# A change to a kernel

A Trainium2 kernel in Tile for eight cores. Each change is traced through the code before it is run; then its result is given, and at the end why.

## The inputs

From the reference program:

~~~python
D_MODEL = 1024
BATCH = 1
SEQ = 512
DEPTH = 2
N_A_LAYERS = DEPTH // 2
N_B_LAYERS = DEPTH - N_A_LAYERS
D_SSM = D_MODEL
SSM_GROUP = 16
N_GROUPS = D_SSM // SSM_GROUP
STATE = 64
N_HEADS = 16
HEAD_DIM = 64
D_ATT = N_HEADS * HEAD_DIM
D_FF = 2816
CONV_W = 3
Q_BLOCK = 128
EPS = 1e-6
DT_MIN = 1e-3
DT_MAX = 1e-1
kernel_name = "yoco_s5_stickbreaking_convffn"
_drawn_inputs = setup_float32
def setup_float32(seed: int = 0) -> dict:
    key = jax.random.key(0)
    ks = jax.random.split(key, 24)
    f32 = jnp.float32
    nrm = lambda k, shape, s: jax.random.normal(k, shape, f32) * s
    n_idx = jnp.arange(STATE, dtype=f32)
    return {
        "x": jax.random.normal(ks[0], (BATCH, SEQ, D_MODEL), f32),
        "norm_mix": 1.0 + nrm(ks[1], (DEPTH, D_MODEL), 0.02),
        "norm_ffn": 1.0 + nrm(ks[2], (DEPTH, D_MODEL), 0.02),
        "norm_kv": 1.0 + nrm(ks[3], (D_MODEL,), 0.02),
        "norm_final": 1.0 + nrm(ks[4], (D_MODEL,), 0.02),
        "ssm_w_in": nrm(ks[5], (N_A_LAYERS, D_MODEL, D_SSM), D_MODEL ** -0.5),
        "ssm_a_re": -0.5 * jnp.exp(nrm(ks[6], (N_A_LAYERS, N_GROUPS, STATE), 0.05)),
        "ssm_a_im": math.pi * n_idx + nrm(ks[7], (N_A_LAYERS, N_GROUPS, STATE), 0.01),
        "ssm_log_dt": jax.random.uniform(ks[8], (N_A_LAYERS, N_GROUPS), f32,
                                         minval=math.log(DT_MIN), maxval=math.log(DT_MAX)),
        "ssm_b_re": nrm(ks[9], (N_A_LAYERS, N_GROUPS, STATE, SSM_GROUP), (2 * SSM_GROUP) ** -0.5),
        "ssm_b_im": nrm(ks[10], (N_A_LAYERS, N_GROUPS, STATE, SSM_GROUP), (2 * SSM_GROUP) ** -0.5),
        "ssm_c_re": nrm(ks[11], (N_A_LAYERS, N_GROUPS, SSM_GROUP, STATE), (2 * STATE) ** -0.5),
        "ssm_c_im": nrm(ks[12], (N_A_LAYERS, N_GROUPS, SSM_GROUP, STATE), (2 * STATE) ** -0.5),
        "ssm_d": nrm(ks[13], (N_A_LAYERS, N_GROUPS, SSM_GROUP), 1.0),
        "ssm_w_glu": nrm(ks[14], (N_A_LAYERS, D_SSM, 2 * D_MODEL), D_SSM ** -0.5),
        "kv_w": nrm(ks[15], (D_MODEL, 2 * D_ATT), D_MODEL ** -0.5),
        "attn_w_q": nrm(ks[16], (N_B_LAYERS, D_MODEL, D_ATT), D_MODEL ** -0.5),
        "attn_w_o": nrm(ks[17], (N_B_LAYERS, D_ATT, D_MODEL), D_ATT ** -0.5),
        "ffn_w_up": nrm(ks[18], (DEPTH, D_MODEL, 2 * D_FF), D_MODEL ** -0.5),
        "ffn_conv_w": nrm(ks[19], (DEPTH, CONV_W, 1, D_FF), CONV_W ** -0.5),
        "ffn_conv_b": nrm(ks[20], (DEPTH, D_FF), 0.01),
        "ffn_w_down": nrm(ks[21], (DEPTH, D_FF, D_MODEL), D_FF ** -0.5),
    }
def setup_float32(seed=0):
    import zlib
    import numpy as np
    out = dict(_drawn_inputs(seed))
    spreads = {}
    factors = {'norm_mix': 5.397,
     'norm_ffn': 2.792,
     'norm_kv': 5.365,
     'norm_final': 2.871,
     'ssm_a_re': 8.0,
     'ssm_b_re': 3.203,
     'ssm_b_im': 3.168,
     'ssm_c_re': 3.215,
     'ssm_c_im': 3.161,
     'ffn_conv_b': 8.0}
    for name, (base, spread) in spreads.items():
        noise = np.random.default_rng([zlib.crc32(name.encode()), seed]).standard_normal(out[name].shape)
        drawn = base * np.exp(spread * noise) if base else spread * noise
        out[name] = __import__('jax').numpy.asarray(drawn.astype(out[name].dtype))
    for name, factor in factors.items():
        out[name] = (out[name] * factor).astype(out[name].dtype)
    return out
def setup_inputs():
    return {k: jnp.asarray(v).astype(jnp.bfloat16) for k, v in setup_float32(0).items()}
~~~

## The kernel

This version passes the check below. Parts that the changes do not touch are left out, as marked.

~~~python
import math
from contextlib import ExitStack
import numpy as np
import concourse.bass as bass
from concourse import mybir
G8 = [list(range(8))]
ACT = mybir.ActivationFunctionType
ALU = mybir.AluOpType
BF = mybir.dt.bfloat16
F32 = mybir.dt.float32
HF = mybir.dt.float16
AX8 = ("core_a", "core_b", "hbm")
TWO_PI = 6.2831845
MAGIC = 12582912.0
def input_shard_spec():
    return {
        "ssm_w_in": (None, None, AX8),
        "ssm_a_re": (None, AX8, None),
        "ssm_a_im": (None, AX8, None),
        "ssm_log_dt": (None, AX8),
        "ssm_b_re": (None, AX8, None, None),
        "ssm_b_im": (None, AX8, None, None),
# ... lines 23 to 30 left out
def _consts():
    p = np.arange(128)
    ident = np.eye(128)
    bmask = (p[:, None] // 16 == p[None, :] // 16).astype(np.float32)
# ... lines 35 to 44 left out
    kv = np.tile(np.arange(9)[None, :], (128, 1))
    cv = np.tile((8 * np.arange(64))[None, :], (128, 1))
# ... lines 47 to 52 left out
def kernel(tc, ins, outs):
# ... lines 54 to 58 left out
    NF = f32_np.shape[1]
    pid = nc.sync.partition_id()
    with tc.sbuf_pool(name="sb", bufs=1) as sb:
        def T(shape, dt, name, tag=None, bufs=1):
            if tag is None:
                return sb.tile(shape, dt, name=name)
            return sb.tile(shape, dt, name=name, tag=tag, bufs=bufs)
        ET = mybir.EngineType
        cur = [None, None]
        stack = ExitStack()
        def scratch(name, engines=()):
            stack.close()
            if name:
                cur[0] = stack.enter_context(tc.sbuf_pool(name=name, bufs=1, reuse_waits="tile"))
                cur[1] = stack.enter_context(tc.psum_pool(name="p" + name, bufs=1, reuse_waits="tile"))
                stack.enter_context(tc.manual_schedule(engines=set(engines)))
        scratch("sc1", (ET.Pool, ET.SP, ET.PE, ET.DVE, ET.Activation))
        def S(shape, dt, name, tag=None, bufs=1):
            if tag is None:
                return cur[0].tile(shape, dt, name=name)
            return cur[0].tile(shape, dt, name=name, tag=tag, bufs=bufs)
        def PS(tag, shape=(128, 512), dt=F32, bufs=None):
            return cur[1].tile(list(shape), dt, name=tag, tag=tag, bufs=bufs or {"mm": 6, "acc": 2, "tr": 2, "b4": 1}[tag])
        V, A, P, TE, SY = nc.vector, nc.scalar, nc.gpsimd, nc.tensor, nc.sync
        cf = T([128, NF], F32, "cf")
# ... lines 84 to 86 left out
        rowsA, rowsN, rowsB = T([16, 128], BF, "rowsA"), T([16, 128], BF, "rowsN"), T([24, 128], BF, "rowsB")
        bst = T([128, 2, 8, 16], BF, "bst")
        cnat = T([128, 192], BF, "cnat")
        win = T([128, 8, 128], BF, "win")
        dcol = T([128, 1], BF, "dcol")
        crow = T([8, 352], BF, "crow")
        wglu = T([128, 8, 2048], BF, "wglu")
        xr = [T([128, 256], BF, f"xr{h}") for h in range(2)]
# ... lines 95 to 99 left out
        gfin = T([128, 256], BF, "gfin")
        warm = T([128, 1], F32, "warm")
        V.memset(warm[:], 0.0)
        CA = [S([128, 9, 4, 48], HF, f"CA{i}") for i in range(2)]
        mm_ = [S([128, 8, 64], HF, f"m{i}") for i in range(2)]
        rho = S([128, 8, 32], F32, "rho")
        V.memset(rho[:, :, 0:1], 0.0)
        for i in range(2):
            V.memset(CA[i][:, :, :, 16:32], 0.0)
            V.memset(mm_[i][:, :, 0:1], 0.0)
        A.dma_start(out=rowsA[0:8, :], in_=ins["ssm_a_re"][0].unsqueeze(1).to_broadcast([8, 2, 64]))
        A.dma_start(out=rowsA[8:16, :], in_=ins["ssm_a_im"][0].unsqueeze(1).to_broadcast([8, 2, 64]))
        A.activation(warm[:], warm[:], ACT.Exp)
        P.dma_start(out=cb[:, 0:384], in_=b16_d[:, 0:384])
        P.dma_start(out=ldt[:], in_=ins["ssm_log_dt"][:, :].to_broadcast([128, 8]))
        for h in range(2):
            SY.dma_start(out=x0[32 * h:32 * h + 32, :], in_=ins["x"][0, bass.ds(pid * 32 + 256 * h, 32), :])
        P.dma_start(out=cf[:, 0:79], in_=f32_d[:, 0:79])
        P.dma_start(out=rowsN[:], in_=ins["norm_mix"].rearrange("l (k c) -> (l k) c", c=128))
        bre = ins["ssm_b_re"][0].rearrange("g p h -> p g h")
        bim = ins["ssm_b_im"][0].rearrange("g p h -> p g h")
        P.dma_start(out=cnat[:, 0:64], in_=ins["ssm_c_re"][0].rearrange("g h p -> (g h) p"))
        P.dma_start(out=cnat[:, 64:128], in_=ins["ssm_c_im"][0].rearrange("g h p -> (g h) p"))
        SY.dma_start(out=bst[0:64, 0], in_=bre)
        SY.dma_start(out=bst[64:128, 0], in_=bim)
        SY.dma_start(out=bst[0:64, 1], in_=bim)
        SY.dma_start(out=bst[64:128, 1], in_=bre)
        wsrc = ins["ssm_w_in"][0].rearrange("(k p) c -> p k c", p=128)
        for k in range(0, 8, 4):
            SY.dma_start(out=win[:, k:k + 4, :], in_=wsrc[:, k:k + 4, :])
        SY.dma_start(out=dcol[:], in_=ins["ssm_d"][0].rearrange("g h -> (g h)").unsqueeze(1))
        def load_glu(k, c, n):
            return SY.dma_start(out=wglu[:, k, c:c + n], in_=ins["ssm_w_glu"][0, 128 * k:128 * k + 128, c:c + n])
        for k in range(2):
            load_glu(k, 0, 1024)
        def load_rest(gate):
            d = SY.dma_start(out=rowsB[0:16, :], in_=ins["norm_ffn"].rearrange("l (k c) -> (l k) c", c=128))
            tc.add_manual_dep(d.ins, gate, mybir.DependencyInfo(mybir.DependencyClass.Sync, mybir.DependencyReason.DATA), reason="after the first gather")
            SY.dma_start(out=rowsB[16:24, :], in_=ins["norm_kv"].rearrange("(k c) -> k c", c=128))
            SY.dma_start(out=crow[0:6, :], in_=ins["ffn_conv_w"].rearrange("l t o c -> (l t o) c"))
            SY.dma_start(out=crow[6:8, :], in_=ins["ffn_conv_b"][:, :])
            for k in range(2, 8):
                load_glu(k, 0, 512)
                load_glu(k, 512, 512)
            for k in range(8):
                load_glu(k, 1024, 512)
                load_glu(k, 1536, 512)
                if k == 3:
                    SY.dma_start(out=cf[:, 79:207], in_=f32_d[:, 79:207])
                    for h in range(2):
                        for j in range(4):
                            SY.dma_start(out=xr[h][32 * j:32 * j + 32, :],
                                         in_=ins["x"][0, bass.ds(pid * 32 + 256 * h, 32), 256 * j:256 * j + 256])
            def load_ffn(l):
                src = ins["ffn_w_up"][l].rearrange("(k p) c -> p k c", p=128)
                for k in range(8):
                    SY.dma_start(out=wup[l][:, k, 0, :], in_=src[:, k, bass.ds(pid * 352, 352)])
                    SY.dma_start(out=wup[l][:, k, 1, :], in_=src[:, k, bass.ds(pid * 352 + 2816, 352)])
                for i in range(3):
                    n = 128 if i < 2 else 96
                    for c in range(0, 1024, 512):
                        SY.dma_start(out=wdn[l][0:n, i, c:c + 512], in_=ins["ffn_w_down"][l, 128 * i:128 * i + n, c:c + 512])
            load_ffn(0)
            kvs = ins["kv_w"].rearrange("(k p) c -> p k c", p=128)
            qsrc = ins["attn_w_q"][0].rearrange("(k p) c -> p k c", p=128)
            for k in range(0, 8, 2):
                SY.dma_start(out=wq[:, k:k + 2, :], in_=qsrc[:, k:k + 2, :])
                SY.dma_start(out=wkv[:, k:k + 2, 0, :], in_=kvs[:, k:k + 2, bass.ds(pid * 128, 128)])
                SY.dma_start(out=wkv[:, k:k + 2, 1, :], in_=kvs[:, k:k + 2, bass.ds(pid * 128 + 1024, 128)])
            SY.dma_start(out=cb[:, 384:896], in_=b16_d[:, 384:896])
            for k in range(8):
                for c in range(0, 1024, 512):
                    SY.dma_start(out=wo[:, k, c:c + 512], in_=ins["attn_w_o"][0, 128 * k:128 * k + 128, c:c + 512])
            load_ffn(1)
            for j in range(4):
                SY.dma_start(out=gfin[32 * j:32 * j + 32, :],
                             in_=ins["norm_final"][256 * j:256 * j + 256].unsqueeze(0).to_broadcast([32, 256]))
        ident, bmask, perm, tri, mones, cmask, bneg = (cb[:, 128 * i:128 * i + 128] for i in range(7))
        kvec, cvec, sel32 = cf[:, 0:9], cf[:, 9:73], cf[:, 79:207]
        sgn, nsgn, mev, mod_, hpi, mhalf = (cf[:, 73 + i:74 + i] for i in range(6))
        def allgather(src, name, n, tag=None, dt=HF, stream=None):
            dst = S([128, 8, n], dt, name, tag, 3)
            with tc.collective(replica_groups=G8, shared_outs=[dst[:]], sems=1, stream=stream) as cc:
                inc = cc.remote_dma_broadcast_einops(dst[:], src, remote_sem=cc.sems[0], repeat="R p f -> S p R f")
                cc.wait_inc(cc.sems[0], inc, acquire=[dst[:]])
            return dst
        def alltoall(src, shape, pattern, name, sizes=None, tag=None, stream=None):
            dst = S(shape, HF, name, tag, 2)
            with tc.collective(replica_groups=G8, shared_outs=[dst[:]], sems=1, stream=stream) as cc:
                inc = cc.remote_dma_broadcast_einops(dst[:], src, remote_sem=cc.sems[0], rearrange=pattern, sizes=sizes)
                cc.wait_inc(cc.sems[0], inc, acquire=[dst[:]])
            return dst
        R, RN = T([128, 16], F32, "R"), T([128, 16], F32, "RN")
# ... lines 193 to 195 left out
        are, aim = R[:, 0:8], R[:, 8:16]
# ... lines 197 to 201 left out
        def late_rows():
# ... lines 203 to 210 left out
            V.tensor_copy(cwt[0:96, 2, :], pt[0:96, 16:24])
        def heat(n, tag="tr"):
            wt = PS(tag)
            for _ in range(n):
                TE.matmul(wt[:, 0:384], ident, cb[:, 0:384], start=True, stop=True)
# ... lines 216 to 221 left out
        dt_ = S([128, 8], F32, "dt_")
        A.activation(dt_[:], ldt[:], ACT.Exp)
        ar, th = S([128, 8], F32, "ar"), S([128, 8], F32, "th")
        V.scalar_tensor_tensor(th[:], aim, 1.0 / (2 * math.pi), dt_[:], op0=ALU.mult, op1=ALU.mult)
        V.tensor_tensor(ar[:], are, dt_[:], ALU.mult)
        shk, shc = [128, 9, 8], [128, 8, 64]
        angk, rdk, mag = (S(shk, F32, n) for n in ("angk", "rdk", "mag"))
        angc, rdc = S(shc, F32, "angc"), S(shc, F32, "rdc")
        kb = kvec.unsqueeze(2).to_broadcast(shk)
        V.tensor_tensor(mag[:], ar[:].unsqueeze(1).to_broadcast(shk), kb, ALU.mult)
        A.activation(mag[:], mag[:], ACT.Exp)
        V.tensor_tensor(angk[:], th[:].unsqueeze(1).to_broadcast(shk), kb, ALU.mult)
        V.tensor_scalar(rdk[:], angk[:], MAGIC, MAGIC, op0=ALU.add, op1=ALU.subtract)
        V.tensor_tensor(angk[:], angk[:], rdk[:], ALU.subtract)
        ss0, jk0 = S([64, 4], F32, "ss0"), S([64, 1024], F32, "jk0")
        A.activation(jk0[:, 0:512], x0[:, 0:512], ACT.Square, accum_out=ss0[:, 0:1])
        V.tensor_tensor_reduce(jk0[:, 512:1024], x0[:, 512:1024], x0[:, 512:1024], 1.0, 1024e-6, ALU.mult, ALU.add, ss0[:, 1:2])
        V.tensor_scalar(ss0[:, 2:3], ss0[:, 0:1], ss0[:, 1:2], 1.0 / 1024, op0=ALU.add, op1=ALU.mult)
        P.tensor_tensor(ss0[:, 3:4], ss0[:, 2:3], mhalf[0:64], ALU.pow)
        rs0 = ss0[:, 3:4]
        def cos_sin(ang, shape, name):
            cs = S([shape[0], 2] + shape[1:], F32, "cs" + name)
            ab = S(shape, F32, "ab" + name)
            A.activation(cs[:, 1], ang[:], ACT.Sin, scale=TWO_PI)
            A.activation(ab[:], ang[:], ACT.Abs)
            A.activation(cs[:, 0], ab[:], ACT.Sin, scale=-TWO_PI, bias=hpi)
            return cs
        csk = cos_sin(angk, shk, "k")
        V.tensor_tensor(angc[:], th[:].unsqueeze(2).to_broadcast(shc), cvec.unsqueeze(1).to_broadcast(shc), ALU.mult)
        h0 = T([64, 1024], HF, "h0")
        V.tensor_scalar(h0[:], x0[:], rs0, None, op0=ALU.mult)
        pt = PS("tr", (128, 1024), HF)
        for b in range(8):
            TE.transpose(pt[:, 64 * b:64 * b + 64], h0[:, 128 * b:128 * b + 128], ident[0:64, 0:64])
        prn = PS("acc")
        TE.matmul(prn[:, 0:16], rowsN[:, :], ident[0:16, 0:16], start=True, stop=True)
        V.tensor_copy(RN[:], prn[:, 0:16])
        V.tensor_copy(cnat[:, 128:192], cnat[:, 0:64])
        ptc = PS("tr")
        for v in range(2):
            TE.matmul(ptc[:, 128 * v:128 * v + 128], cnat[:, 64 * v:64 * v + 128], ident, start=True, stop=True, skip_group_check=True)
        h0T = [T([128, 8, 32], HF, f"h0T{h}") for h in range(2)]
        h0g = [S([128, 8, 256], HF, f"h0g{h}") for h in range(2)]
        for h in range(2):
            gate = V.tensor_tensor(h0T[h][:], pt[:, 0:512].rearrange("p (b h t) -> p h b t", b=8, h=2)[:, h],
                                   g_nm0.unsqueeze(2).to_broadcast([128, 8, 32]), ALU.mult)
        with tc.collective(replica_groups=G8, shared_outs=[h0g[0][:], h0g[1][:]], sems=2) as cc:
            incs = [cc.remote_dma_broadcast_einops(h0g[h][:], h0T[h][:].rearrange("p k t -> p (k t)"), remote_sem=cc.sems[h],
                                                   repeat="R p f -> S p R f") for h in range(2)]
            for h in range(2):
                cc.wait_inc(cc.sems[h], incs[h], acquire=[h0g[h][:]])
        load_rest(gate.ins.name)
        ARI, ARh, ARx = S([128, 2, 9, 8], F32, "ARI"), S([128, 2, 9, 8], HF, "ARh"), S([128, 2, 8, 8, 16], HF, "ARx")
        V.tensor_tensor(ARI[:], csk[:], mag[:].unsqueeze(1).to_broadcast([128, 2, 9, 8]), ALU.mult)
        V.tensor_copy(ARh[:], ARI[:])
        XYc = S([128, 2, 8, 16], HF, "XYc")
        A.activation(XYc[:, 0].rearrange("p g h -> p (g h)"), ptc[:, 0:128], ACT.Copy, scale=sgn)
        A.mul(XYc[:, 1].rearrange("p g h -> p (g h)"), ptc[:, 128:256], -1.0)
        for v in range(2):
            A.copy(ARx[:, v], ARI[:, v, 0:8, :].unsqueeze(3).to_broadcast([128, 8, 8, 16]))
        V.tensor_scalar(am[:, 0], ARI[:, 0, 1, :], 1.0, None, op0=ALU.subtract)
        V.tensor_copy(am[:, 1], ARI[:, 1, 1, :])
        V.tensor_tensor(p1[:], am[:], are.unsqueeze(1).to_broadcast([128, 2, 8]), ALU.mult)
        V.tensor_tensor(p2[:], am[:], aim.unsqueeze(1).to_broadcast([128, 2, 8]), ALU.mult)
        V.tensor_tensor(f_[:, 0], p1[:, 0], p2[:, 1], ALU.add)
        V.tensor_tensor(f_[:, 1], p1[:, 1], p2[:, 0], ALU.subtract)
        V.tensor_tensor(f_[:], f_[:], den[:].unsqueeze(1).to_broadcast([128, 2, 8]), ALU.mult)
        V.tensor_scalar(bst[:, 1], bst[:, 1], nsgn, None, op0=ALU.mult)
        m1, m2 = (S([128, 2, 8, 16], F32, f"bm{i}") for i in range(2))
        XY = S([128, 2, 8, 16], HF, "XY")
        for mt, v in ((m1, 0), (m2, 1)):
            V.tensor_tensor(mt[:], bst[:], f_[:, v, :].unsqueeze(1).unsqueeze(3).to_broadcast([128, 2, 8, 16]), ALU.mult)
        V.tensor_tensor(XY[:, 0], m1[:, 0], m2[:, 1], ALU.add)
        V.tensor_tensor(XY[:, 1], m1[:, 1], m2[:, 0], ALU.subtract)
        def ks(a, k):
            return a.unsqueeze(1).to_broadcast([128, k, 8, 16])
        def kg(v, k):
            return ARh[:, v, 0:k, :].unsqueeze(3).to_broadcast([128, k, 8, 16])
        c1, c2 = S([128, 9, 8, 16], HF, "c1"), S([128, 9, 8, 16], HF, "c2")
        P.tensor_tensor(c1[:], ks(XYc[:, 0], 9), kg(0, 9), ALU.mult)
        P.tensor_tensor(c2[:], ks(XYc[:, 1], 9), kg(1, 9), ALU.mult)
        P.tensor_copy(rho[:, :, 1:32], mag[:, 8, :].unsqueeze(2).to_broadcast([128, 8, 31]))
        V.tensor_scalar(rdc[:], angc[:], MAGIC, MAGIC, op0=ALU.add, op1=ALU.subtract)
        V.tensor_tensor(angc[:], angc[:], rdc[:], ALU.subtract)
        csc = cos_sin(angc, shc, "c")
        cosT, sinT = csc[:, 0], csc[:, 1]
        q1, q2, AB = (S([128, 8, 8, 16], HF, n) for n in ("q1", "q2", "AB"))
        V.tensor_tensor(q1[:], ks(XY[:, 0], 8), ARx[:, 0], ALU.mult)
        V.tensor_tensor(q2[:], ks(XY[:, 1], 8), ARx[:, 1], ALU.mult)
        V.tensor_tensor(AB[:], q1[:], q2[:], ALU.add)
        heat(9)
        us = S([128, 8, 64], HF, "us")
        use = [S([128, 8, 64], HF, f"use{e}") for e in range(2)]
        upp = [None, None]
        def umm(h):
            upp[h] = PS("acc")
            h0v = h0g[h][:].rearrange("p r (k t) -> p k r t", k=8)
            for k in range(8):
                TE.matmul(upp[h][:, 0:256].rearrange("p (r t) -> p r t", r=8), win[:, k, :], h0v[:, k], start=(k == 0), stop=(k == 7), skip_group_check=True)
        def uev(h):
            src = upp[h][:, 0:256].rearrange("p (c r) -> p r c", r=8)
            A.activation(use[0][:, :, 32 * h:32 * h + 32], src, ACT.Copy, scale=mev)
            V.tensor_scalar(use[1][:, :, 32 * h:32 * h + 32], src, mod_, None, op0=ALU.mult)
            A.copy(us[:, :, 32 * h:32 * h + 32], src)
        W = S([128, 8, 192], HF, "W")
        pB = PS("b4", (128, 4, 512))
        def bmm(h):
            for v in range(2):
                for e in range(2):
                    for r in range(8):
                        for gp in range(4):
                            o = pB[:, gp, 256 * h:256 * h + 128].rearrange("p (e v c) -> p e v c", e=2, v=2)[:, e, v, :]
                            TE.matmul(o, W[32 * gp:32 * gp + 32, 7 - r, 64 * v:64 * v + 128], use[e][32 * gp:32 * gp + 32, r, 32 * h:32 * h + 32],
                                      start=(r == 0), stop=(r == 7), skip_group_check=True)
        umm(0)
        ptw = [PS("tr", (128, 4, 128), HF) for _ in range(2)]
        for k in range(8):
            TE.transpose(ptw[k // 4][:, k % 4, :], AB[:, k].rearrange("p g h -> p (g h)"), ident)
        A.copy(W[:, 0:4, 0:128], ptw[0][:])
        V.tensor_copy(W[:, 4:8, 0:128], ptw[1][:])
        uev(0)
        V.tensor_scalar(W[:, :, 128:192], W[:, :, 0:64], -1.0, None, op0=ALU.mult)
        gl = T([128, 1], F32, "gl")
        A.activation(gl[:], warm[:], ACT.Gelu_apprx_tanh)
        bmm(0)
        for e in range(2):
            V.tensor_tensor(CA[0][:, :, :, 32 * e:32 * e + 16],
                            c1[:].rearrange("p k (a e) h -> p k a e h", e=2)[:, :, :, e, :],
                            c2[:].rearrange("p k (a e) h -> p k a e h", e=2)[:, :, :, e, :], ALU.add)
        umm(1)
        Kr, Kj = S([128, 8, 128], HF, "Kr"), S([128, 9, 128], HF, "Kj")
        for half in range(2):
            pk = PS("tr")
            for jj in range(4):
                j = half * 4 + jj
                for e in range(2):
                    TE.matmul(pk[:, jj * 128:jj * 128 + 128].rearrange("p (a e h) -> p a e h", e=2, h=16)[:, :, e, :],
                              XY[:, 0].rearrange("p g h -> p (g h)"),
                              CA[0][:, j, :, 32 * e:32 * e + 16], start=(jj == 0 and e == 0), stop=True, skip_group_check=True)
            A.copy(Kr[:, half * 4:half * 4 + 4, :], pk[:].rearrange("p (j c) -> p j c", j=4))
            if half == 0:
                P.tensor_tensor(Kj[:, 0:4, :], Kr[:, 0:4, :], bmask.unsqueeze(1).to_broadcast([128, 4, 128]), ALU.mult)
        Bt, Bu, St = ([S([128, 8, 32], F32, f"{n}{h}") for h in range(2)] for n in ("Bt", "Bu", "St"))
        cr = S([128, 8], F32, "cr")
        def rot(h):
            c = slice(32 * h, 32 * h + 32)
            pv = pB[:, :, 256 * h:256 * h + 128].rearrange("p g (e v c) -> p v g e c", e=2, v=2)
            for t, v, tb in ((Bt, 0, cosT), (Bu, 1, sinT)):
                V.tensor_tensor(t[h][:].rearrange("p (g e) c -> p g e c", e=2), pv[:, v], tb[:, :, c].rearrange("p (g e) c -> p g e c", e=2), ALU.mult)
            V.tensor_tensor(Bt[h][:], Bt[h][:], Bu[h][:], ALU.add)
        def scan(h):
            if h:
                V.tensor_tensor(cr[:], St[0][:, :, 31], mag[:, 8, :], ALU.mult)
                V.tensor_tensor(Bt[1][:, :, 0], Bt[1][:, :, 0], cr[:], ALU.add)
            V.tensor_tensor_scan(St[h][:].rearrange("p g c -> p (g c)"), rho[:].rearrange("p g c -> p (g c)"),
                                 Bt[h][:].rearrange("p g c -> p (g c)"), 0.0, ALU.mult, ALU.add)
            n = 32 if h == 0 else 31
            for i, tb in enumerate((cosT, sinT)):
                V.tensor_tensor(mm_[i][:, :, 32 * h + 1:32 * h + 1 + n], tb[:, :, 32 * h:32 * h + n], St[h][:, :, 0:n], ALU.mult)
        for kk in range(0, 9, 3):
            px = PS("tr", (128, 3, 4, 2, 16))
            for e in range(2):
                TE.matmul(px[:, :, :, e, :], perm, CA[0][:, kk:kk + 3, :, 32 * e:32 * e + 16], start=(e == 0), stop=True, skip_group_check=True)
            o = CA[1][:, kk:kk + 3, :, :]
            for e in range(2):
                A.copy(o[:, :, :, 32 * e:32 * e + 16], px[:, :, :, e, :])
        rot(0)
        dcf = S([128, 1], F32, "dcf")
        V.tensor_copy(dcf[:], dcol[:])
        V.tensor_scalar(Kj[:, 8, :], ident, dcf[:], None, op0=ALU.mult)
        V.tensor_tensor(Kj[:, 4:8, :], Kr[:, 4:8, :], bmask.unsqueeze(1).to_broadcast([128, 4, 128]), ALU.mult)
        scan(0)
        uev(1)
        bmm(1)
        rot(1)
        scan(1)
        yg, ysb = [T([128, 8, 32], HF, f"yg{h}") for h in range(2)], [T([128, 8, 4, 8], HF, f"ysb{h}") for h in range(2)]
        for h in range(2):
            yp = PS("acc")
            ypv = yp[:, 0:256].rearrange("p (r c) -> p r c", r=8)
            c = slice(32 * h, 32 * h + 32)
            TE.matmul(ypv[:], Kj[:, 8, :], us[:, :, c], start=True, stop=False, skip_group_check=True)
            for j in range(8):
                TE.matmul(ypv[:, j:8, :], Kj[:, j, :], us[:, 0:8 - j, c], start=False, stop=False, skip_group_check=True)
            for i in range(2):
                for r in range(8):
                    for e in range(2):
                        for gp in range(4):
                            TE.matmul(ypv[32 * gp:32 * gp + 32, r, :], CA[i][:, r + 1, gp, 16 * e:16 * e + 32],
                                      mm_[i][:, 2 * gp + e, c], start=False, stop=(i == 1 and e == 1), skip_group_check=True)
            A.activation(ysb[h][:], yp[:, 0:256].rearrange("p (r s c) -> p s c r", r=8, s=8), ACT.Gelu_apprx_tanh)
            with tc.collective(replica_groups=G8, shared_outs=[yg[h][:]], sems=1, stream=h) as cc:
                inc = cc.remote_dma_broadcast_einops(yg[h][:], ysb[h][:].rearrange("p s c r -> p s (c r)"), remote_sem=cc.sems[0], rearrange="R p S f -> S p R f")
                cc.wait_inc(cc.sems[0], inc, acquire=[yg[h][:]])
        scratch("sc2", (ET.Pool, ET.SP, ET.PE, ET.DVE, ET.Activation))
        xs = [None, None]
        wqs, wks, wvs = (T([128, 8, 128], HF, n) for n in ("wqs", "wks", "wvs"))
        def fold():
            P.tensor_tensor(wqs[:], wq[:], g_nm1.unsqueeze(2).to_broadcast([128, 8, 128]), ALU.mult)
            P.tensor_tensor(wks[:], wkv[:, :, 0, :], g_kv.unsqueeze(2).to_broadcast([128, 8, 128]), ALU.mult)
            P.tensor_tensor(wvs[:], wkv[:, :, 1, :], g_kv.unsqueeze(2).to_broadcast([128, 8, 128]), ALU.mult)
        def rowpack(lhs, w, base, pz, c0):
            for k in range(8):
                for j in range(4):
                    TE.matmul(pz[32 * j:32 * j + 32, c0:c0 + 256], lhs(k), w[:, k, base + 256 * j:base + 256 * j + 256],
                              start=(k == 0), stop=(k == 7), skip_group_check=True)
        gz, sqs, hbs, hv, rss = {}, {}, {}, {}, {}
        def glu(h):
            gz[h] = PS("mm")
            for v in range(2):
                rowpack(lambda k: yg[h][:, k, :], wglu, 1024 * v, gz[h], 256 * v)
        def glu2(h):
            z = gz[h]
            sg = T([128, 256], F32, f"sg{h}")
            A.activation(sg[:], z[:, 256:512], ACT.Tanh, scale=0.5)
            V.scalar_tensor_tensor(sg[:], sg[:], 1.0, z[:, 0:256], op0=ALU.add, op1=ALU.mult)
            x1 = T([128, 256], F32, f"x1{h}")
            V.scalar_tensor_tensor(x1[:], sg[:], 0.5, xr[h][:], op0=ALU.mult, op1=ALU.add)
            xs[h] = x1
        def nsq(h, name):
            junk = S([128, 256], HF, "junk" + name, "junk", 2)
            ss = T([128, 1], F32, "ss" + name)
            A.activation(junk[:], xs[h][:], ACT.Square, accum_out=ss[:])
            sqs[h] = ss
        def nsel(h, name):
            pt = PS("tr")
            TE.matmul(pt[:, 0:1], sel32, sqs[h][:], start=True, stop=True)
            nt = T([128, 2], F32, "nt" + name)
            V.tensor_scalar(nt[:, 0:1], pt[:, 0:1], 1.0 / 1024, 1e-6, op0=ALU.mult, op1=ALU.add)
            P.tensor_tensor(nt[:, 1:2], nt[:, 0:1], mhalf, ALU.pow)
            rss[h] = nt[:, 1:2]
        def nhb(h, name):
            hb = T([128, 256], HF, "hb" + name)
            V.tensor_scalar(hb[:], xs[h][:], rss[h], None, op0=ALU.mult)
            hbs[h] = hb
# ... lines 457 to 472 left out
        def upmm(l, h, i, v):
            n = 128 if i < 2 else 96
            gus[l, h, i, v] = PS("mm")
            for k in range(8):
                TE.matmul(gus[l, h, i, v][0:n, 0:256].rearrange("p (r t) -> p r t", r=8),
                          wup[l][:, k, v, 128 * i:128 * i + n], hv[h][:, :, k, :],
                          start=(k == 0), stop=(k == 7), skip_group_check=True)
# ... lines 480 to 499 left out
        def upm(l, h, i):
            n = 128 if i < 2 else 96
            at = S([128, 256], HF, f"at{l}{h}{i}", "at", 6)
            V.tensor_tensor(at[0:n].rearrange("p (a s t) -> p s a t", a=2, s=8),
                            acs[l, h, i][0:n].rearrange("p (s a t) -> p s a t", s=8, a=2),
                            gus[l, h, i, 1][0:n, 0:256].rearrange("p (s a t) -> p s a t", s=8, a=2), ALU.mult)
            acts[l, h, i] = at
        def up(l, h, i):
            upg(l, h, i)
            upmm(l, h, i, 1)
            upc(l, h, i)
            upm(l, h, i)
# ... lines 512 to 526 left out
        def send(l, h):
            rvs[l, h] = alltoall(parts[l, h][:].rearrange("p j a c -> p (j a c)"), [128, 8, 256], "R (S t) (q c) -> S (q t) R c",
                                 f"rv{l}{h}", sizes={"q": 8, "t": 16}, tag="rv", stream=h)
# ... lines 530 to 543 left out
        def proj(h, w, pz, c0):
            for k in range(8):
                TE.matmul(pz[:, c0:c0 + 256].rearrange("p (r t) -> p r t", r=8), w[:, k, :], hv[h][:, :, k, :],
                          start=(k == 0), stop=(k == 7), skip_group_check=True)
        def qproj(h):
            qp = PS("mm")
            proj(h, wqs, qp, 0)
            qTs[h] = T([128, 256], HF, f"qT{h}")
            A.mul(qTs[h][:], qp[:, 0:256], 0.125)
        def kproj(h):
            kp = PS("mm")
            proj(h, wks, kp, 0)
            V.tensor_copy(kT[:, 256 * h:256 * h + 256], kp[:, 0:256])
        def vproj(h):
            vp = PS("mm")
            proj(h, wvs, vp, 0)
            vTs[h] = T([128, 256], HF, f"vT{h}")
            A.copy(vTs[h][:], vp[:, 0:256])
        def vtr(h):
            pt = PS("tr", (128, 1024), HF)
            for a in range(2):
                TE.transpose(pt[:, 128 * a:128 * a + 128], vTs[h][:, 128 * a:128 * a + 128], ident)
            V.tensor_copy(vv[:, 2 * h:2 * h + 2, :], pt[:, 0:256].rearrange("p (a c) -> p a c", a=2))
        def diag2(ap):
            return ap.rearrange("p (b c) -> p b c", c=128)[:, 0::2, :]
        def score(h, n, q):
# ... lines 570 to 579 left out
            L = S([128, 512], HF, "L" + nm, "L", 6)
            A.activation(L[:, 0:wd], z[:, 0:wd], ACT.Softplus)
            Ls[h, n, q] = L
        def maskL(h, n):
            L = Ls[h, n, h]
            if True:
                V.scalar_tensor_tensor(diag2(L[:, 0:384]), diag2(L[:, 0:384]), 60000.0, cmask.unsqueeze(1).to_broadcast([128, 2, 128]), op0=ALU.min, op1=ALU.mult)
        def weigh(h, n, q):
            z, L = zs[h, n, q], Ls[h, n, q]
            dg = q == h
            wd = 384 if dg else 512
            def acc(o, w, r):
                TE.matmul(o, w, r, start=False, stop=True, skip_group_check=True)
            if dg:
# ... lines 594 to 615 left out
        def osend(h):
            ob = T([128, 8, 32], HF, f"ob{h}")
            V.tensor_copy(ob[:], ops[h, 0][:, 0:256].rearrange("p (s t) -> p s t", s=8))
            obs[h] = alltoall(ob[:], [128, 8, 32], "R p S f -> S p R f", f"og{h}", stream=h)
        def oproj(h):
            wp = PS("mm")
            rowpack(lambda k: obs[h][:, k, :], wo, 0, wp, 0)
            x3 = T([128, 256], F32, f"x3{h}")
            V.tensor_tensor(x3[:], wp[:, 0:256], xs[h][:], ALU.add)
            xs[h] = x3
        def finish(h):
            fo = T([128, 256], BF, f"fo{h}")
            V.scalar_tensor_tensor(fo[:], xs[h][:], rss[h], gfin[:], op0=ALU.mult, op1=ALU.mult)
            fg = allgather(fo[:], f"fg{h}", 256, "gx", BF, stream=h)
            for j in range(4):
                (A if h and j % 2 else SY).dma_start(
                    out=out[0, 256 * h:256 * h + 256, 256 * j:256 * j + 256].rearrange("(r t) c -> t r c", r=8),
                    in_=fg[32 * j:32 * j + 32, :, :])
# ... lines 634 to 741 left out
        with tc.collective(replica_groups=G8, shared_outs=[dst[:]], sems=2, stream=1) as cc:
# ... lines 743 to 746 left out
            for c in range(2):
                cc.wait_inc(cc.sems[c], inc, acquire=[dst[64 * c:64 * c + 64]])
        heat(8)
        summ(1, 1, 0, 64)
# ... lines 751 to 756 left out
~~~

## The check

Each version is built for the chip and then run in the instruction-level simulator with its race detector on. The run must end, and the outputs must be finite and agree with the reference within bounds. A version can fail by a data race, a semaphore race, a deadlock, NaN or inf, wrong values, a read of memory that it has not written, or a refusal by the build. The simulator fills memory that was never written with NaN and refuses most reads of bytes that still belong to an earlier tile. Tile gives a tile its slot at its first write; tiles of one tag take their slots in the order in which the code first writes them, while other ready work may be reordered; a deadlock over slots is found when the kernel is built.

## Change 1, to the kernel above

~~~diff
--- before.py
+++ after.py
@@ -102,7 +102,7 @@
         V.memset(warm[:], 0.0)
         CA = [S([128, 9, 4, 48], HF, f"CA{i}") for i in range(2)]
         mm_ = [S([128, 8, 64], HF, f"m{i}") for i in range(2)]
-        rho = S([128, 8, 32], F32, "rho")
+        rho = S([128, 8, 64], F32, "rho")
         V.memset(rho[:, :, 0:1], 0.0)
         for i in range(2):
             V.memset(CA[i][:, :, :, 16:32], 0.0)
@@ -120,36 +120,32 @@
         bim = ins["ssm_b_im"][0].rearrange("g p h -> p g h")
         P.dma_start(out=cnat[:, 0:64], in_=ins["ssm_c_re"][0].rearrange("g h p -> (g h) p"))
         P.dma_start(out=cnat[:, 64:128], in_=ins["ssm_c_im"][0].rearrange("g h p -> (g h) p"))
-        SY.dma_start(out=bst[0:64, 0], in_=bre)
-        SY.dma_start(out=bst[64:128, 0], in_=bim)
-        SY.dma_start(out=bst[0:64, 1], in_=bim)
-        SY.dma_start(out=bst[64:128, 1], in_=bre)
+        bld = [(bst[0:64, 0], bre), (bst[64:128, 0], bim), (bst[0:64, 1], bim), (bst[64:128, 1], bre)]
         wsrc = ins["ssm_w_in"][0].rearrange("(k p) c -> p k c", p=128)
         for k in range(0, 8, 4):
             SY.dma_start(out=win[:, k:k + 4, :], in_=wsrc[:, k:k + 4, :])
-        SY.dma_start(out=dcol[:], in_=ins["ssm_d"][0].rearrange("g h -> (g h)").unsqueeze(1))
         def load_glu(k, c, n):
             return SY.dma_start(out=wglu[:, k, c:c + n], in_=ins["ssm_w_glu"][0, 128 * k:128 * k + 128, c:c + n])
-        for k in range(2):
-            load_glu(k, 0, 1024)
+        for i in range(5):
+            load_glu(i // 2, 1024 * (i % 2), 1024)
+            if i < 4:
+                SY.dma_start(out=bld[i][0], in_=bld[i][1])
         def load_rest(gate):
             d = SY.dma_start(out=rowsB[0:16, :], in_=ins["norm_ffn"].rearrange("l (k c) -> (l k) c", c=128))
             tc.add_manual_dep(d.ins, gate, mybir.DependencyInfo(mybir.DependencyClass.Sync, mybir.DependencyReason.DATA), reason="after the first gather")
             SY.dma_start(out=rowsB[16:24, :], in_=ins["norm_kv"].rearrange("(k c) -> k c", c=128))
             SY.dma_start(out=crow[0:6, :], in_=ins["ffn_conv_w"].rearrange("l t o c -> (l t o) c"))
             SY.dma_start(out=crow[6:8, :], in_=ins["ffn_conv_b"][:, :])
-            for k in range(2, 8):
-                load_glu(k, 0, 512)
-                load_glu(k, 512, 512)
-            for k in range(8):
-                load_glu(k, 1024, 512)
-                load_glu(k, 1536, 512)
-                if k == 3:
-                    SY.dma_start(out=cf[:, 79:207], in_=f32_d[:, 79:207])
-                    for h in range(2):
-                        for j in range(4):
-                            SY.dma_start(out=xr[h][32 * j:32 * j + 32, :],
-                                         in_=ins["x"][0, bass.ds(pid * 32 + 256 * h, 32), 256 * j:256 * j + 256])
+            SY.dma_start(out=dcol[:], in_=ins["ssm_d"][0].rearrange("g h -> (g h)").unsqueeze(1))
+            load_glu(2, 1024, 1024)
+            for k in range(3, 8):
+                load_glu(k, 0, 1024)
+                load_glu(k, 1024, 1024)
+            SY.dma_start(out=cf[:, 79:207], in_=f32_d[:, 79:207])
+            for h in range(2):
+                for j in range(4):
+                    SY.dma_start(out=xr[h][32 * j:32 * j + 32, :],
+                                 in_=ins["x"][0, bass.ds(pid * 32 + 256 * h, 32), 256 * j:256 * j + 256])
             def load_ffn(l):
                 src = ins["ffn_w_up"][l].rearrange("(k p) c -> p k c", p=128)
                 for k in range(8):
@@ -228,17 +224,20 @@
         angk, rdk, mag = (S(shk, F32, n) for n in ("angk", "rdk", "mag"))
         angc, rdc = S(shc, F32, "angc"), S(shc, F32, "rdc")
         kb = kvec.unsqueeze(2).to_broadcast(shk)
-        V.tensor_tensor(mag[:], ar[:].unsqueeze(1).to_broadcast(shk), kb, ALU.mult)
-        A.activation(mag[:], mag[:], ACT.Exp)
-        V.tensor_tensor(angk[:], th[:].unsqueeze(1).to_broadcast(shk), kb, ALU.mult)
-        V.tensor_scalar(rdk[:], angk[:], MAGIC, MAGIC, op0=ALU.add, op1=ALU.subtract)
-        V.tensor_tensor(angk[:], angk[:], rdk[:], ALU.subtract)
         ss0, jk0 = S([64, 4], F32, "ss0"), S([64, 1024], F32, "jk0")
         A.activation(jk0[:, 0:512], x0[:, 0:512], ACT.Square, accum_out=ss0[:, 0:1])
         V.tensor_tensor_reduce(jk0[:, 512:1024], x0[:, 512:1024], x0[:, 512:1024], 1.0, 1024e-6, ALU.mult, ALU.add, ss0[:, 1:2])
         V.tensor_scalar(ss0[:, 2:3], ss0[:, 0:1], ss0[:, 1:2], 1.0 / 1024, op0=ALU.add, op1=ALU.mult)
         P.tensor_tensor(ss0[:, 3:4], ss0[:, 2:3], mhalf[0:64], ALU.pow)
         rs0 = ss0[:, 3:4]
+        V.tensor_tensor(mag[:], ar[:].unsqueeze(1).to_broadcast(shk), kb, ALU.mult)
+        A.activation(mag[:], mag[:], ACT.Exp)
+        V.tensor_tensor(angk[:], th[:].unsqueeze(1).to_broadcast(shk), kb, ALU.mult)
+        V.tensor_scalar(rdk[:], angk[:], MAGIC, MAGIC, op0=ALU.add, op1=ALU.subtract)
+        V.tensor_tensor(angk[:], angk[:], rdk[:], ALU.subtract)
+        prn = PS("acc")
+        TE.matmul(prn[:, 0:16], rowsN[:, :], ident[0:16, 0:16], start=True, stop=True)
+        V.tensor_copy(cnat[:, 128:192], cnat[:, 0:64])
         def cos_sin(ang, shape, name):
             cs = S([shape[0], 2] + shape[1:], F32, "cs" + name)
             ab = S(shape, F32, "ab" + name)
@@ -247,16 +246,13 @@
             A.activation(cs[:, 0], ab[:], ACT.Sin, scale=-TWO_PI, bias=hpi)
             return cs
         csk = cos_sin(angk, shk, "k")
-        V.tensor_tensor(angc[:], th[:].unsqueeze(2).to_broadcast(shc), cvec.unsqueeze(1).to_broadcast(shc), ALU.mult)
         h0 = T([64, 1024], HF, "h0")
         V.tensor_scalar(h0[:], x0[:], rs0, None, op0=ALU.mult)
         pt = PS("tr", (128, 1024), HF)
         for b in range(8):
             TE.transpose(pt[:, 64 * b:64 * b + 64], h0[:, 128 * b:128 * b + 128], ident[0:64, 0:64])
-        prn = PS("acc")
-        TE.matmul(prn[:, 0:16], rowsN[:, :], ident[0:16, 0:16], start=True, stop=True)
         V.tensor_copy(RN[:], prn[:, 0:16])
-        V.tensor_copy(cnat[:, 128:192], cnat[:, 0:64])
+        V.tensor_tensor(angc[:], th[:].unsqueeze(2).to_broadcast(shc), cvec.unsqueeze(1).to_broadcast(shc), ALU.mult)
         ptc = PS("tr")
         for v in range(2):
             TE.matmul(ptc[:, 128 * v:128 * v + 128], cnat[:, 64 * v:64 * v + 128], ident, start=True, stop=True, skip_group_check=True)
@@ -275,10 +271,12 @@
         V.tensor_tensor(ARI[:], csk[:], mag[:].unsqueeze(1).to_broadcast([128, 2, 9, 8]), ALU.mult)
         V.tensor_copy(ARh[:], ARI[:])
         XYc = S([128, 2, 8, 16], HF, "XYc")
+        A.copy(ARx[:, 0], ARI[:, 0, 0:8, :].unsqueeze(3).to_broadcast([128, 8, 8, 16]))
         A.activation(XYc[:, 0].rearrange("p g h -> p (g h)"), ptc[:, 0:128], ACT.Copy, scale=sgn)
         A.mul(XYc[:, 1].rearrange("p g h -> p (g h)"), ptc[:, 128:256], -1.0)
-        for v in range(2):
-            A.copy(ARx[:, v], ARI[:, v, 0:8, :].unsqueeze(3).to_broadcast([128, 8, 8, 16]))
+        A.copy(ARx[:, 1], ARI[:, 1, 0:8, :].unsqueeze(3).to_broadcast([128, 8, 8, 16]))
+        P.tensor_scalar(rdc[:], angc[:], MAGIC, MAGIC, op0=ALU.add, op1=ALU.subtract)
+        P.tensor_tensor(angc[:], angc[:], rdc[:], ALU.subtract)
         V.tensor_scalar(am[:, 0], ARI[:, 0, 1, :], 1.0, None, op0=ALU.subtract)
         V.tensor_copy(am[:, 1], ARI[:, 1, 1, :])
         V.tensor_tensor(p1[:], am[:], are.unsqueeze(1).to_broadcast([128, 2, 8]), ALU.mult)
@@ -300,84 +298,57 @@
         c1, c2 = S([128, 9, 8, 16], HF, "c1"), S([128, 9, 8, 16], HF, "c2")
         P.tensor_tensor(c1[:], ks(XYc[:, 0], 9), kg(0, 9), ALU.mult)
         P.tensor_tensor(c2[:], ks(XYc[:, 1], 9), kg(1, 9), ALU.mult)
-        P.tensor_copy(rho[:, :, 1:32], mag[:, 8, :].unsqueeze(2).to_broadcast([128, 8, 31]))
-        V.tensor_scalar(rdc[:], angc[:], MAGIC, MAGIC, op0=ALU.add, op1=ALU.subtract)
-        V.tensor_tensor(angc[:], angc[:], rdc[:], ALU.subtract)
+        P.tensor_copy(rho[:, :, 1:64], mag[:, 8, :].unsqueeze(2).to_broadcast([128, 8, 63]))
         csc = cos_sin(angc, shc, "c")
         cosT, sinT = csc[:, 0], csc[:, 1]
         q1, q2, AB = (S([128, 8, 8, 16], HF, n) for n in ("q1", "q2", "AB"))
         V.tensor_tensor(q1[:], ks(XY[:, 0], 8), ARx[:, 0], ALU.mult)
         V.tensor_tensor(q2[:], ks(XY[:, 1], 8), ARx[:, 1], ALU.mult)
         V.tensor_tensor(AB[:], q1[:], q2[:], ALU.add)
-        heat(9)
-        us = S([128, 8, 64], HF, "us")
-        use = [S([128, 8, 64], HF, f"use{e}") for e in range(2)]
+        heat(6)
+        us, use = S([128, 8, 64], HF, "us"), S([128, 8, 2, 64], HF, "use")
         upp = [None, None]
         def umm(h):
             upp[h] = PS("acc")
             h0v = h0g[h][:].rearrange("p r (k t) -> p k r t", k=8)
             for k in range(8):
                 TE.matmul(upp[h][:, 0:256].rearrange("p (r t) -> p r t", r=8), win[:, k, :], h0v[:, k], start=(k == 0), stop=(k == 7), skip_group_check=True)
-        def uev(h):
-            src = upp[h][:, 0:256].rearrange("p (c r) -> p r c", r=8)
-            A.activation(use[0][:, :, 32 * h:32 * h + 32], src, ACT.Copy, scale=mev)
-            V.tensor_scalar(use[1][:, :, 32 * h:32 * h + 32], src, mod_, None, op0=ALU.mult)
-            A.copy(us[:, :, 32 * h:32 * h + 32], src)
+        def uview(h):
+            return upp[h][:, 0:256].rearrange("p (c r) -> p r c", r=8)
         W = S([128, 8, 192], HF, "W")
-        pB = PS("b4", (128, 4, 512))
-        def bmm(h):
-            for v in range(2):
-                for e in range(2):
-                    for r in range(8):
-                        for gp in range(4):
-                            o = pB[:, gp, 256 * h:256 * h + 128].rearrange("p (e v c) -> p e v c", e=2, v=2)[:, e, v, :]
-                            TE.matmul(o, W[32 * gp:32 * gp + 32, 7 - r, 64 * v:64 * v + 128], use[e][32 * gp:32 * gp + 32, r, 32 * h:32 * h + 32],
-                                      start=(r == 0), stop=(r == 7), skip_group_check=True)
         umm(0)
+        umm(1)
+        A.activation(use[:, :, 0, 0:32], uview(0), ACT.Copy, scale=mev)
+        V.tensor_scalar(use[:, :, 1, 0:32], uview(0), mod_, None, op0=ALU.mult)
         ptw = [PS("tr", (128, 4, 128), HF) for _ in range(2)]
         for k in range(8):
             TE.transpose(ptw[k // 4][:, k % 4, :], AB[:, k].rearrange("p g h -> p (g h)"), ident)
+        A.activation(use[:, :, 0, 32:64], uview(1), ACT.Copy, scale=mev)
+        V.tensor_scalar(use[:, :, 1, 32:64], uview(1), mod_, None, op0=ALU.mult)
         A.copy(W[:, 0:4, 0:128], ptw[0][:])
         V.tensor_copy(W[:, 4:8, 0:128], ptw[1][:])
-        uev(0)
         V.tensor_scalar(W[:, :, 128:192], W[:, :, 0:64], -1.0, None, op0=ALU.mult)
-        gl = T([128, 1], F32, "gl")
-        A.activation(gl[:], warm[:], ACT.Gelu_apprx_tanh)
-        bmm(0)
+        pB = PS("b4", (128, 4, 512))
+        for v in range(2):
+            for r in range(8):
+                for gp in range(4):
+                    o = pB[:, gp, 0:256].rearrange("p (v e c) -> p v e c", v=2, e=2)[:, v]
+                    TE.matmul(o, W[32 * gp:32 * gp + 32, 7 - r, 64 * v:64 * v + 128], use[32 * gp:32 * gp + 32, r],
+                              start=(r == 0), stop=(r == 7), skip_group_check=True)
+        for h in range(2):
+            A.copy(us[:, :, 32 * h:32 * h + 32], uview(h))
         for e in range(2):
             V.tensor_tensor(CA[0][:, :, :, 32 * e:32 * e + 16],
                             c1[:].rearrange("p k (a e) h -> p k a e h", e=2)[:, :, :, e, :],
                             c2[:].rearrange("p k (a e) h -> p k a e h", e=2)[:, :, :, e, :], ALU.add)
-        umm(1)
         Kr, Kj = S([128, 8, 128], HF, "Kr"), S([128, 9, 128], HF, "Kj")
         for half in range(2):
-            pk = PS("tr")
-            for jj in range(4):
-                j = half * 4 + jj
-                for e in range(2):
-                    TE.matmul(pk[:, jj * 128:jj * 128 + 128].rearrange("p (a e h) -> p a e h", e=2, h=16)[:, :, e, :],
-                              XY[:, 0].rearrange("p g h -> p (g h)"),
-                              CA[0][:, j, :, 32 * e:32 * e + 16], start=(jj == 0 and e == 0), stop=True, skip_group_check=True)
-            A.copy(Kr[:, half * 4:half * 4 + 4, :], pk[:].rearrange("p (j c) -> p j c", j=4))
-            if half == 0:
-                P.tensor_tensor(Kj[:, 0:4, :], Kr[:, 0:4, :], bmask.unsqueeze(1).to_broadcast([128, 4, 128]), ALU.mult)
-        Bt, Bu, St = ([S([128, 8, 32], F32, f"{n}{h}") for h in range(2)] for n in ("Bt", "Bu", "St"))
-        cr = S([128, 8], F32, "cr")
-        def rot(h):
-            c = slice(32 * h, 32 * h + 32)
-            pv = pB[:, :, 256 * h:256 * h + 128].rearrange("p g (e v c) -> p v g e c", e=2, v=2)
-            for t, v, tb in ((Bt, 0, cosT), (Bu, 1, sinT)):
-                V.tensor_tensor(t[h][:].rearrange("p (g e) c -> p g e c", e=2), pv[:, v], tb[:, :, c].rearrange("p (g e) c -> p g e c", e=2), ALU.mult)
-            V.tensor_tensor(Bt[h][:], Bt[h][:], Bu[h][:], ALU.add)
-        def scan(h):
-            if h:
-                V.tensor_tensor(cr[:], St[0][:, :, 31], mag[:, 8, :], ALU.mult)
-                V.tensor_tensor(Bt[1][:, :, 0], Bt[1][:, :, 0], cr[:], ALU.add)
-            V.tensor_tensor_scan(St[h][:].rearrange("p g c -> p (g c)"), rho[:].rearrange("p g c -> p (g c)"),
-                                 Bt[h][:].rearrange("p g c -> p (g c)"), 0.0, ALU.mult, ALU.add)
-            n = 32 if h == 0 else 31
-            for i, tb in enumerate((cosT, sinT)):
-                V.tensor_tensor(mm_[i][:, :, 32 * h + 1:32 * h + 1 + n], tb[:, :, 32 * h:32 * h + n], St[h][:, :, 0:n], ALU.mult)
+            pk = PS("tr", (128, 4, 4, 2, 16))
+            for e in range(2):
+                TE.matmul(pk[:, :, :, e, :], XY[:, 0].rearrange("p g h -> p (g h)"), CA[0][:, 4 * half:4 * half + 4, :, 32 * e:32 * e + 16],
+                          start=(e == 0), stop=True, skip_group_check=True)
+            A.copy(Kr[:, half * 4:half * 4 + 4, :], pk[:].rearrange("p j a e h -> p j (a e h)"))
+            P.tensor_tensor(Kj[:, 4 * half:4 * half + 4, :], Kr[:, 4 * half:4 * half + 4, :], bmask.unsqueeze(1).to_broadcast([128, 4, 128]), ALU.mult)
         for kk in range(0, 9, 3):
             px = PS("tr", (128, 3, 4, 2, 16))
             for e in range(2):
@@ -385,34 +356,36 @@
             o = CA[1][:, kk:kk + 3, :, :]
             for e in range(2):
                 A.copy(o[:, :, :, 32 * e:32 * e + 16], px[:, :, :, e, :])
-        rot(0)
-        dcf = S([128, 1], F32, "dcf")
-        V.tensor_copy(dcf[:], dcol[:])
-        V.tensor_scalar(Kj[:, 8, :], ident, dcf[:], None, op0=ALU.mult)
-        V.tensor_tensor(Kj[:, 4:8, :], Kr[:, 4:8, :], bmask.unsqueeze(1).to_broadcast([128, 4, 128]), ALU.mult)
-        scan(0)
-        uev(1)
-        bmm(1)
-        rot(1)
-        scan(1)
-        yg, ysb = [T([128, 8, 32], HF, f"yg{h}") for h in range(2)], [T([128, 8, 4, 8], HF, f"ysb{h}") for h in range(2)]
+        gl = T([128, 1], F32, "gl")
+        A.activation(gl[:], warm[:], ACT.Gelu_apprx_tanh)
+        Bt, Bu, St = (S([128, 8, 64], F32, n) for n in ("Bt", "Bu", "St"))
+        pv = pB[:, :, 0:256].rearrange("p g (v e c) -> p v g e c", e=2, v=2)
+        for t, v, tb in ((Bt, 0, cosT), (Bu, 1, sinT)):
+            V.tensor_tensor(t[:].rearrange("p (g e) c -> p g e c", e=2), pv[:, v], tb.rearrange("p (g e) c -> p g e c", e=2), ALU.mult)
+        V.tensor_tensor(Bt[:], Bt[:], Bu[:], ALU.add)
+        V.tensor_tensor_scan(St[:].rearrange("p g c -> p (g c)"), rho[:].rearrange("p g c -> p (g c)"),
+                             Bt[:].rearrange("p g c -> p (g c)"), 0.0, ALU.mult, ALU.add)
+        for i, tb in enumerate((cosT, sinT)):
+            V.tensor_tensor(mm_[i][:, :, 1:64], tb[:, :, 0:63], St[:, :, 0:63], ALU.mult)
+        heat(2)
+        yp = PS("acc")
+        ypv = yp[:].rearrange("p (r c) -> p r c", r=8)
+        TE.matmul(ypv[:], Kj[:, 8, :], us[:], start=True, stop=False, skip_group_check=True)
+        for j in range(8):
+            TE.matmul(ypv[:, j:8, :], Kj[:, j, :], us[:, 0:8 - j, :], start=False, stop=False, skip_group_check=True)
+        for i in range(2):
+            for r in range(8):
+                for e in range(2):
+                    for gp in range(4):
+                        TE.matmul(ypv[32 * gp:32 * gp + 32, r, :], CA[i][:, r + 1, gp, 16 * e:16 * e + 32],
+                                  mm_[i][:, 2 * gp + e, :], start=False, stop=(i == 1 and e == 1), skip_group_check=True)
+        ysb = T([128, 8, 2, 4, 8], HF, "ysb")
         for h in range(2):
-            yp = PS("acc")
-            ypv = yp[:, 0:256].rearrange("p (r c) -> p r c", r=8)
-            c = slice(32 * h, 32 * h + 32)
-            TE.matmul(ypv[:], Kj[:, 8, :], us[:, :, c], start=True, stop=False, skip_group_check=True)
-            for j in range(8):
-                TE.matmul(ypv[:, j:8, :], Kj[:, j, :], us[:, 0:8 - j, c], start=False, stop=False, skip_group_check=True)
-            for i in range(2):
-                for r in range(8):
-                    for e in range(2):
-                        for gp in range(4):
-                            TE.matmul(ypv[32 * gp:32 * gp + 32, r, :], CA[i][:, r + 1, gp, 16 * e:16 * e + 32],
-                                      mm_[i][:, 2 * gp + e, c], start=False, stop=(i == 1 and e == 1), skip_group_check=True)
-            A.activation(ysb[h][:], yp[:, 0:256].rearrange("p (r s c) -> p s c r", r=8, s=8), ACT.Gelu_apprx_tanh)
-            with tc.collective(replica_groups=G8, shared_outs=[yg[h][:]], sems=1, stream=h) as cc:
-                inc = cc.remote_dma_broadcast_einops(yg[h][:], ysb[h][:].rearrange("p s c r -> p s (c r)"), remote_sem=cc.sems[0], rearrange="R p S f -> S p R f")
-                cc.wait_inc(cc.sems[0], inc, acquire=[yg[h][:]])
+            A.activation(ysb[:, :, h], yp[:].rearrange("p (r h s c) -> p h s c r", r=8, h=2, s=8)[:, h], ACT.Gelu_apprx_tanh)
+        yg = T([128, 8, 64], HF, "yg")
+        with tc.collective(replica_groups=G8, shared_outs=[yg[:]], sems=1, stream=1) as cc:
+            inc = cc.remote_dma_broadcast_einops(yg[:], ysb[:].rearrange("p s h c r -> p s (h c r)"), remote_sem=cc.sems[0], rearrange="R p S f -> S p R f")
+            cc.wait_inc(cc.sems[0], inc, acquire=[yg[:]])
         scratch("sc2", (ET.Pool, ET.SP, ET.PE, ET.DVE, ET.Activation))
         xs = [None, None]
         wqs, wks, wvs = (T([128, 8, 128], HF, n) for n in ("wqs", "wks", "wvs"))
@@ -428,8 +401,10 @@
         gz, sqs, hbs, hv, rss = {}, {}, {}, {}, {}
         def glu(h):
             gz[h] = PS("mm")
-            for v in range(2):
-                rowpack(lambda k: yg[h][:, k, :], wglu, 1024 * v, gz[h], 256 * v)
+            for k in range(8):
+                for j in range(4):
+                    TE.matmul(gz[h][32 * j:32 * j + 32, :].rearrange("p (v c) -> p v c", v=2), yg[:, k, 32 * h:32 * h + 32],
+                              wglu[:, k, :].rearrange("p (v c) -> p v c", v=2)[:, :, 256 * j:256 * j + 256], start=(k == 0), stop=(k == 7), skip_group_check=True)
         def glu2(h):
             z = gz[h]
             sg = T([128, 256], F32, f"sg{h}")
~~~

### Trace

1. The diff, in order.
- `rho` grows to [128, 8, 64] F32.
- The four `bst` loads become a list `bld`, issued between `load_glu` calls. The `dcol` load moves into `load_rest`, and the wglu loads become 1024 columns wide.
- The `mag`/`angk` block moves below the `ss0` block. `prn` (tag acc), its matmul and the `cnat` copy move up. The `angc` multiply moves down.
- The `ARx[:, 0]` copy moves ahead of `XYc`. The `rdc`/`angc` rounding goes from V to P.
- `use` becomes one tile [128, 8, 2, 64]. `uev`, `bmm`, `rot` and `scan` go, with one pass over 64 columns in place of two halves. `pB` (tag b4) uses columns 0:256 of each bank. `pk` becomes one four-block matmul per e. Both halves of `Kj` 0:8 are masked on P.
- `Bt`, `Bu`, `St` become single tiles. The removed block holds `cr`, `dcf` and the writes of `Kj[:, 8, :]` and `Kj[:, 4:8, :]`. `yp` fills a bank. `ysb` and `yg` become single tiles with one collective on stream 1. `glu` reads the new `yg`.

2. Loads. Do the new loops cover wglu? Trips i = 0 to 4 give (0, 0), (0, 1024), (1, 0), (1, 1024), (2, 0). `load_rest` adds (2, 1024), then both halves for k = 3 to 7. That is all sixteen pieces once each. The `bld` entries for i = 0 to 3 are the same four source and destination pairs as before, so `bst` is complete.

3. Moved arithmetic. `mag` reads `ar` and `kb`, both defined above it. `prn` needs `rowsN` and `ident`, both loaded earlier. `RN` is still copied from `prn` before the `h0T` multiplies. `angc` is written by V before the P rounding, and `cos_sin(angc, ...)` comes after that rounding. The P operations have SBUF operands only, so the rule that GpSimd cannot access PSUM is respected. These moves leave every read with its writer.

4. PSUM slots. In this scope acc has 2 banks, tr 2 and b4 4, eight in all. Among the printed lines, acc is taken by `prn`, `upp[0]`, `upp[1]`, `yp`. Could `umm(1)` stall? It takes `prn`'s slot, whose last reader, `V.tensor_copy(RN[:], prn[:, 0:16])`, is earlier in the code. `yp` takes the slot of `upp[0]`, whose last reader is the `us` copy for h = 0, also earlier. The tr order is pt, ptc, heat, the two ptw, pk, pk, three px, heat. Each pair's readers stand before the next taker, for instance the two `W` copies before the first `pk`. No slot cycle appears in the printed lines.

5. `pB` accumulation. For v = 0, r = 0, gp = 0 the output is bank 0, columns 0:128, viewed [128, 2, 64]. The moving operand `use[0:32, 0]` is [32, 2, 64], so shapes agree. The last trip, v = 1, r = 7, gp = 3, writes bank 3, columns 128:256, from `W[96:128, 0, 64:192]`. The v = 1 start clears the has_written bits of the whole bank, but the v = 0 group in that bank ended at r = 7, and the Trainium skill says that only bits are cleared, not data. The four row tiles go to four different banks, so different row tiles never share one. This closes.

6. `pk` has 4·4·2·16 = 512 fp32 columns, one bank. e = 0 starts and clears the bits. e = 1 has `start=False` on other columns, whose bits are clear, so it overwrites. `Kr` is copied per half, and P writes `Kj[:, 0:4]` and then `Kj[:, 4:8]`. That replaces the removed V multiply for 4:8.

7. Scan. `rho` column 0 of each group is zeroed by `V.memset(rho[:, :, 0:1], 0.0)`, and P writes columns 1:64. The scan therefore restarts at each 64-column group, and the carry `cr` is no longer needed. `mm_` column 0 is zeroed and 1:64 come from `St[:, :, 0:63]`, matching the old 32 + 31 columns. The view of `pB` is (v e c), the order that the matmuls write. Values hold here.

8. What does the `yp` chain read? The first matmul is `TE.matmul(ypv[:], Kj[:, 8, :], us[:], start=True, ...)`. `Kj` is [128, 9, 128], so index 8 is the ninth plane, 128 HF columns. Its old writer was `V.tensor_scalar(Kj[:, 8, :], ident, dcf[:], None, op0=ALU.mult)`, fed by `V.tensor_copy(dcf[:], dcol[:])`. Both carry a minus sign in the hunk at new line 356.

9. Are they re-added elsewhere? The only added writer of `Kj` is `P.tensor_tensor(Kj[:, 4 * half:4 * half + 4, :], ...)`. half = 0 writes planes 0 to 3, half = 1 writes planes 4 to 7, and the loop ends. Plane 8 has none. `dcol` is still loaded in `load_rest`, but no printed line reads it any more.

10. Could a left-out line write it? `Kj` is created at `Kr, Kj = S(...)`. From there to the read, the code is the rest of the 57-line hunk, one unchanged matmul line for `px` (old line 384), and the 36-line hunk. The 57 and 36 new lines count out in full. The left-out blocks lie before `Kj` exists or after `scratch("sc2", ...)`. No hidden writer fits.

11. What do the bytes hold? Planes 0 to 7 give `Kj` its slot, so the slot exists when plane 8 is read. No earlier scratch pool precedes `sc1`, and `Kj` has no shared tag, so nothing printed shows an older tile there. The bytes are memory never written, filled with NaN. The matmul covers all 512 columns of the bank, so every element of `yp` would take NaN from it, and Gelu, `ysb` and the collective would carry it on. This step is reached on every schedule.

12. Remaining places. `ysb[:, :, h]` is [128, 8, 4, 8] against the `yp` view p, s, c, r with the same sizes, so it agrees. `yg` is [128, 8, 64] with f = (h c r), 64 long, and `glu` takes `yg[:, k, 32 * h:32 * h + 32]`, the (c r) part of half h. In `glu` the output is [32, 2, 256], 512 columns in one bank, each j in its own quadrant with its own start at k = 0, so the clear stays in that quadrant. Shapes and order hold.

13. Space. `rho` grows by 1 KiB per partition and the other merged tiles keep their size or shrink. The full total cannot be formed, and the growth is small.

14. Weighing. Everything else traced closes. The one certain fault is the lost write of `Kj[:, 8, :]`: the first `yp` matmul should read bytes that no instruction wrote. NaN in later tiles would be its consequence, so the first event is the unwritten read. The forecast is a failure by that read, with a NaN report as the nearest alternative.

Verdict before the run: it reads memory that it has not written, or goes out of bounds (chance of passing: 3 in 100).

### Result

The version read memory that it had not written, or went out of bounds.

~~~text
concourse.bass_interp.WorkerFailure: Worker process crashed during simulation: 1 (exit code 1), 2 (exit code 1), 3 (exit code 1), 4 (exit code 1), 5 (exit code 1), 6 (exit code 1), 7 (exit code 1), 8 (exit code 1)
Worker 1 raised RuntimeError: Attempt to read data for sbuf tensor Kj_499 (id: 80) accessed memory that's uninitialized
(The other workers' errors are in this exception's `raised`, and on stderr.)
~~~

## Trying a fix

Steps 8 to 11 of the trace already found this fault: the message's sbuf tensor Kj_499 is `Kj`, whose plane 8 the first `yp` matmul reads with no writer left. The repair has to supply `ident` scaled by `dcol` in `Kj[:, 8, :]` ahead of that matmul.

~~~diff
--- before.py
+++ after.py
@@ -343,4 +343,7 @@
                             c2[:].rearrange("p k (a e) h -> p k a e h", e=2)[:, :, :, e, :], ALU.add)
         Kr, Kj = S([128, 8, 128], HF, "Kr"), S([128, 9, 128], HF, "Kj")
+        dcf = S([128, 1], F32, "dcf")
+        V.tensor_copy(dcf[:], dcol[:])
+        V.tensor_scalar(Kj[:, 8, :], ident, dcf[:], None, op0=ALU.mult)
         for half in range(2):
             pk = PS("tr", (128, 4, 4, 2, 16))
~~~

The two restored V instructions write all 128 columns of plane 8 before the `yp` matmul in code order, and planes 0 to 7 keep their P writers, so every plane is written. `dcf` adds one small tile. `dcol` now loads after the gate in `load_rest`, and that gate stands earlier on V, so V waiting for it closes no cycle. The remaining risk is a second fault that the unwritten read hid, in the merged scan, the single collective or left-out users of `yg`. Chance of passing: 82 in 100.

The patched version passed the check.

The run confirms that writing plane 8 was enough for the check. The patched version was not run on a chip. The patch cures the fault and keeps the merged passes whole, adding one small tile and two V instructions. Of the forecast's "two restored V instructions write all 128 columns of plane 8", only the second writes the plane; the first fills `dcf`. No other printed slice of `Kj` lacks a writer.

## Why change 1 failed

The rule that decides the case is the check's own, as stated: a version can fail by a read of memory that it has not written, and the first `yp` matmul reads an unwritten operand here. Before the change, the V multiply into `Kj[:, 8, :]` stood ahead of the `yp` loop and met it. A chip would be harmed too (not run): by the code, the diagonal `ssm_d` term is never formed, and whatever bytes stand in plane 8 are multiplied into every column of `yp`.

The trace in hindsight. The forecast was right. Steps 8 to 10 decided it. Step 4 speaks only for the printed lines, as it says: lines left out before the changed code may also use tag acc, but no line between `prn` and `yp` is left out. Step 13 forms no total, and `rho` does grow by 8 · 32 · 4 = 1024 bytes. The patched version adds only the write of plane 8 and the `dcf` tile and copy that feed it, and then passes, so it also settles for the check the doubts over PSUM slots, the `pB` groups, the longer scan and the `yg` layout.

To carry over. When a rewrite merges per-half code and deletes a mixed block, list every slice that the block wrote and that a later line still reads, and find a writer ahead of that read for each, above all a slice outside the new loop's range, such as plane 8 of nine.
